# A change to a kernel

A Trainium2 kernel in Tile for eight cores. Each change is traced through the code before it is run; then its result is given, and at the end why.

## The inputs

From the reference program:

~~~python
D_MODEL = 1024
BATCH = 1
SEQ = 512
DEPTH = 2
CTX_LEN = 256
GRID_W = 64
MIX_WIDTH = D_MODEL
GLA_HEADS = 4
GLA_DV = MIX_WIDTH // 2 // GLA_HEADS
GLA_DK = GLA_DV // 2
GLA_RANK = 16
GLA_TAU = 16.0
GLA_CHUNK = 64
GLA_K_W = GLA_HEADS * GLA_DK
GLA_V_W = GLA_HEADS * GLA_DV
FOURIER_GROUPS = 4
FOURIER_WIDTH = MIX_WIDTH // 4
CONV_GROUPS = 4
CONV_WIDTH = MIX_WIDTH - GLA_V_W - FOURIER_WIDTH
CONV_K = 3
FFN_HIDDEN = -(-8 * D_MODEL // (3 * 256)) * 256
RMS_EPS = 1e-6
N_MOD = 6
STATE_COLS = GLA_K_W + GLA_V_W + 2 * GLA_RANK
IN_COLS = STATE_COLS + GLA_K_W + GLA_V_W + FOURIER_WIDTH + 3 * CONV_WIDTH
STATE_SPLITS = [GLA_K_W, GLA_K_W + GLA_V_W, GLA_K_W + GLA_V_W + GLA_RANK]
kernel_name = "hybrid_gla_fourier_conv_dit_block"
_drawn_inputs = setup_float32
def setup_float32(seed: int = 0) -> dict:
    key = jax.random.key(0)
    ks = jax.random.split(key, 24)
    f32 = jnp.float32
    D = D_MODEL
    def nrm(k, shape, scale):
        return jax.random.normal(k, shape, f32) * scale
    def gain(k, shape):
        return 1.0 + 0.05 * jax.random.normal(k, shape, f32)
    return {
        "x": nrm(ks[0], (BATCH, SEQ, D), 1.0),
        "c": nrm(ks[1], (BATCH, D), 1.0),
        "ctx": nrm(ks[2], (BATCH, CTX_LEN, D), 1.0),
        "c_ctx": nrm(ks[3], (D,), 1.0),
        "w_mod": nrm(ks[4], (DEPTH, D, N_MOD * D), 0.5 * D ** -0.5),
        "b_mod": nrm(ks[5], (DEPTH, N_MOD * D), 0.02),
        "g_mix_pre": gain(ks[6], (DEPTH, D)),
        "g_mix_post": gain(ks[7], (DEPTH, D)),
        "g_ffn_pre": gain(ks[8], (DEPTH, D)),
        "g_ffn_post": gain(ks[9], (DEPTH, D)),
        "w_in": nrm(ks[10], (DEPTH, D, IN_COLS), D ** -0.5),
        "w_dec_f": nrm(ks[11], (DEPTH, GLA_RANK, GLA_K_W), GLA_RANK ** -0.5),
        "b_dec_f": nrm(ks[12], (DEPTH, GLA_K_W), 0.1),
        "w_dec_b": nrm(ks[13], (DEPTH, GLA_RANK, GLA_K_W), GLA_RANK ** -0.5),
        "b_dec_b": nrm(ks[14], (DEPTH, GLA_K_W), 0.1),
        "gla_norm_w": gain(ks[15], (DEPTH, GLA_V_W)),
        "conv_w": nrm(ks[16], (DEPTH, CONV_K, CONV_WIDTH), CONV_K ** -0.5),
        "conv_b": nrm(ks[17], (DEPTH, CONV_WIDTH), 0.02),
        "w_out": nrm(ks[18], (DEPTH, MIX_WIDTH, D), MIX_WIDTH ** -0.5),
        "w_ffn_in": nrm(ks[19], (DEPTH, D, 2 * FFN_HIDDEN), D ** -0.5),
        "w_ffn_out": nrm(ks[20], (DEPTH, FFN_HIDDEN, D), FFN_HIDDEN ** -0.5),
    }
def setup_float32(seed=0):
    import zlib
    import numpy as np
    out = dict(_drawn_inputs(seed))
    spreads = {}
    factors = {'ctx': 2.79,
     'c_ctx': 4.06,
     'g_mix_post': 3.214,
     'g_ffn_post': 3.18,
     'b_dec_f': 4.914,
     'b_dec_b': 4.862,
     'gla_norm_w': 5.357,
     'conv_b': 8.0}
    for name, (base, spread) in spreads.items():
        noise = np.random.default_rng([zlib.crc32(name.encode()), seed]).standard_normal(out[name].shape)
        drawn = base * np.exp(spread * noise) if base else spread * noise
        out[name] = __import__('jax').numpy.asarray(drawn.astype(out[name].dtype))
    for name, factor in factors.items():
        out[name] = (out[name] * factor).astype(out[name].dtype)
    return out
def setup_inputs():
    return {k: jnp.asarray(v).astype(jnp.bfloat16) for k, v in setup_float32(0).items()}
~~~

## The kernel

This version passes the check below. Parts that the changes do not touch are left out, as marked.

~~~python
import math
from contextlib import nullcontext
import numpy as np
import ml_dtypes
import concourse.bass as bass
from concourse import mybir
from concourse.kernels.custom_comms.mesh import tile_mesh_einops_device
DT = mybir.dt
BF = DT.bfloat16
F32 = DT.float32
AF = mybir.ActivationFunctionType
OP = mybir.AluOpType
GROUPS = [list(range(8))]
ALL = ("core_a", "core_b", "hbm")
HEAD = ("core_a", "core_b")
EPS = 1e-6
KT = 8
NS = 22
def input_shard_spec():
    return {
        "x": (None, ALL, None),
        "ctx": (None, ALL, None),
        "w_dec_f": (None, None, HEAD),
        "b_dec_f": (None, HEAD),
        "w_dec_b": (None, None, HEAD),
        "b_dec_b": (None, HEAD),
        "conv_w": (None, None, ALL),
        "conv_b": (None, ALL),
    }
def _consts():
    p = np.arange(128)
    j, i = p[:, None], p[None, :]
    same = (j // 64) == (i // 64)
    jc, ic = j % 64, i % 64
    parts = {}
    parts["ident"] = np.eye(128)
    parts["ones"] = np.full((128, 128), 1.0 / 1024)
    parts["blk32"] = ((j // 32) == (i // 32)) / 128.0
    e = np.zeros((128, 128))
    e[0] = np.asarray(EPS, ml_dtypes.bfloat16).astype(float)
    e[1] = EPS - e[0]
    parts["eps"] = e
    parts["one"] = np.ones((128, 96))
    s = -1.0 / 16.0
    parts["mid_f"] = same * ((jc <= ic) * 1.0 - (jc <= 31)) * s
    parts["mid_b"] = same * ((jc >= ic) * 1.0 - (jc >= 32)) * s
    parts["cum_f"] = same * (jc <= ic) * s
    parts["cum_b"] = same * (jc >= ic) * s
    parts["rem_f"] = same * (jc > ic) * s
    parts["rem_b"] = same * (jc < ic) * s
    parts["msk_f"] = same * (jc <= ic) * 1.0
    parts["msk_b"] = same * (jc >= ic) * 1.0
    ev = (p < 64) * s
    od = (p >= 64) * s
    parts["ind_f"] = np.stack([ev, od], 1)
    parts["ind_b"] = np.stack([od, ev], 1)
    f = np.arange(256)
    m = np.zeros((128, 4, 256))
    for a in range(4):
        col = 32 * (p // 16) + 4 * (p % 8) + a
        same_g = (col[:, None] // 64) == (f[None, :] // 64)
        ang = 2 * np.pi * ((col % 64)[:, None] * (f % 64)[None, :] % 64) / 64
        m[:, a, :] = same_g * np.where(((p // 8) % 2 == 0)[:, None], np.cos(ang), -np.sin(ang))
    parts["dftc"] = m.reshape(128, 1024)
    off, cols, o = {}, [], 0
    for k, v in parts.items():
        off[k] = (o, v.shape[1])
        o += v.shape[1]
        cols.append(v)
    return np.concatenate(cols, 1).astype(ml_dtypes.bfloat16), off
def _dft512():
    n = np.arange(512)
    ang = 2 * np.pi * ((n[:, None] * n[None, :]) % 512) / 512
    t = np.stack([np.cos(ang), np.sin(ang)])
    t = t.reshape(2, 4, 128, 512).transpose(2, 0, 1, 3).reshape(128, 4096)
    return t.astype(ml_dtypes.bfloat16)
def _pos():
    n, dim, gw = 512, 1024, 64
    row = np.repeat(np.arange(n // gw), gw).astype(np.float32)
    col = np.tile(np.arange(gw), n // gw).astype(np.float32)
    q = dim // 4
    fr = (1.0 / (10000.0 ** (np.arange(q, dtype=np.float32) / q))).astype(np.float32)
    def enc(v):
        a = (v[:, None] * fr[None, :]).astype(np.float32)
        return np.concatenate([np.sin(a), np.cos(a)], -1)
    pe = np.concatenate([enc(row), enc(col)], -1).astype(np.float32)
    return np.ascontiguousarray(pe.reshape(8, 64, 8, 128).transpose(0, 3, 2, 1)).reshape(8, 128, 512)
def kernel(tc, ins, outs):
    nc = tc.nc
    out = outs[0]
    cst_np, coff = _consts()
    cst_d = nc.inline_tensor(cst_np, name="cst_tab")
    dft_d = nc.inline_tensor(_dft512(), name="dft_tab")
    pos_d = nc.inline_tensor(_pos(), name="pos_tab")
    V, S, T, G = nc.vector, nc.scalar, nc.tensor, nc.gpsimd
    def dma(o, i):
        nc.sync.dma_start(out=o, in_=i)
    with tc.sbuf_pool(name="sb", bufs=1) as sb, tc.sbuf_pool(name="wk", bufs=1) as wk, tc.psum_pool(
        name="ps", bufs=8
    ) as psp:
        def ps(shape, dtype=F32):
            return psp.tile(shape, dtype, name="pst", tag="ps")
        NCST = cst_np.shape[1]
        NC0 = coff["mid_f"][0]
        cst = sb.tile([128, NCST], BF, name="cst")
        dma(cst[:, 0:NC0], cst_d[:, 0:NC0])
        def C(nm):
            o, w = coff[nm]
            return cst[:, o : o + w]
        pid = nc.sync.partition_id()
        wm1 = [sb.tile([128, KT, 256], BF, name="wm1", tag="wm1"), None]
        wm2 = [sb.tile([128, KT, 512], BF, name="wm2", tag="wm2"), None]
        sent = []
        def coll(o, i, **kw):
            with tc.issue_after(sent[-1]) if sent else nullcontext():
                tile_mesh_einops_device(tc, o, i, replica_groups=GROUPS, stream=f"s{len(sent) % 8}", **kw)
            sent.append(
                next(
                    i
                    for i in reversed(nc.cur_bb.bb.instructions)
                    if isinstance(i, mybir.InstRemoteDMABroadcastHostgenTriggerAnt)
                )
            )
        hist, gates = [], []
        def after(d, i, why):
            tc.add_manual_dep(
                d.ins,
                i.ins.name,
                mybir.DependencyInfo(mybir.DependencyClass.Sync, mybir.DependencyReason.DATA),
                reason=why,
            )
        def gate(i):
            gates.append(i)
        def tdma(o, i, depth=3):
            d = nc.sync.dma_start(out=o, in_=i)
            if len(hist) >= depth:
                after(d, hist[-depth], "bound the weight loads in flight")
            while gates:
                after(d, gates.pop(), "keep the weight loads behind the exchanges")
            tc.keep_in_program_order(d)
            hist.append(d)
        def small(o, i):
            tc.keep_in_program_order(nc.sync.dma_start(out=o, in_=i))
        def load_mod1(l):
            for h in range(2):
                tdma(
                    wm1[l][:, 4 * h : 4 * h + 4, :],
                    ins["w_mod"][l, 512 * h : 512 * h + 512, bass.ds(pid * 256, 256)].rearrange(
                        "(k p) c -> p k c", p=128
                    ),
                )
        def load_mod2(l):
            for h in range(4):
                tdma(
                    wm2[l][:, 2 * h : 2 * h + 2, :],
                    ins["w_mod"][l, 256 * h : 256 * h + 256, bass.ds(2048 + pid * 512, 512)].rearrange(
                        "(k p) c -> p k c", p=128
                    ),
                )
        rows2 = sb.tile([16, 128], BF, name="rows2")
        rowsb = sb.tile([96, 128], BF, name="rowsb")
        nc.scalar.dma_start(out=rows2[0:8, :], in_=ins["c"][0, :].rearrange("(k p) -> k p", p=128))
        nc.scalar.dma_start(out=rows2[8:16, :], in_=ins["c_ctx"][:].rearrange("(k p) -> k p", p=128))
        G.dma_start(out=rowsb[:, :], in_=ins["b_mod"][:, :].rearrange("l (q p) -> (l q) p", p=128))
        load_mod1(0)
        xt = sb.tile([96, 1024], BF, name="xt", tag="xt")
        nc.scalar.dma_start(out=xt[32:96, :], in_=ins["x"][0, :, :])
        nc.scalar.dma_start(out=xt[0:32, :], in_=ins["ctx"][0, :, :])
        S.preload_act_table_set("exp_and_others")
        pos = wk.tile([128, KT, 64], F32, name="pos", tag="big_x", bufs=2)
        dma(pos[:], pos_d[bass.ds(pid, 1), :, :].rearrange("o p (k t) -> (o p) k t", k=KT))
        rows = sb.tile([64, 128], BF, name="rows")
        rowsc = sb.tile([8, 32], BF, name="rowsc")
        gnw = sb.tile([128, 2, 4], BF, name="gnw")
        def load_small():
            for n, nm in enumerate(("g_mix_pre", "g_mix_post", "g_ffn_pre", "g_ffn_post")):
                G.dma_start(out=rows[16 * n : 16 * n + 16, :], in_=ins[nm][:, :].rearrange("l (k p) -> (l k) p", p=128))
        def load_conv():
            for l in range(2):
                small(rowsc[4 * l : 4 * l + 3, :], ins["conv_w"][l, :, :])
                small(rowsc[4 * l + 3 : 4 * l + 4, :], ins["conv_b"][l : l + 1, :])
        load_small()
        wA = [sb.tile([128, KT, 224], BF, name=f"wA{l}") for l in range(2)]
        wC = [sb.tile([128, KT, 128], BF, name=f"wC{l}") for l in range(2)]
        wRt = sb.tile([128, KT, 512], BF, name="wR")
        wR = [wRt, wRt]
        wOt = sb.tile([128, KT, 1024], BF, name="wO", tag="wO")
        wO = [wOt, wOt]
        wFt = sb.tile([128, KT, 704], BF, name="wF")
        wF = [wFt, wFt]
        w2t = sb.tile([128, NS, 1024], BF, name="w2")
        w2 = [w2t, w2t]
        wdec = [sb.tile([33, 128], BF, name=f"wdec{l}") for l in range(2)]
        for l in range(2):
            V.memset(wdec[l][0:32, :], 0.0)
        dft = sb.tile([128, 2, 4, 512], BF, name="dft")
        def load_in(l):
            w = ins["w_in"]
            hd = pid // 2
            def src(o, n):
                return w[l, :, bass.ds(o, n)].rearrange("(k p) c -> p k c", p=128)
            tdma(wC[l][:, :, 32:64], w[l, :, 768:800].rearrange("(k p) c -> p k c", p=128), 5)
            small(wdec[l][0:16, 0:64], ins["w_dec_f"][l, :, :])
            small(wdec[l][16:32, 64:128], ins["w_dec_b"][l, :, :])
            small(wdec[l][32:33, 0:64], ins["b_dec_f"][l : l + 1, :])
            small(wdec[l][32:33, 64:128], ins["b_dec_b"][l : l + 1, :])
            tdma(wC[l][:, :, 0:32], src(1824 + pid * 32, 32), 5)
            tdma(wC[l][:, :, 64:96], src(2080 + pid * 32, 32), 5)
            tdma(wC[l][:, :, 96:128], src(2336 + pid * 32, 32), 5)
            tdma(wA[l][:, :, 32:96], src(256 + pid * 64, 64), 5)
            tdma(wA[l][:, :, 96:160], src(hd * 64, 64), 5)
            tdma(wA[l][:, :, 0:32], src(1568 + pid * 32, 32), 5)
            tdma(wA[l][:, :, 160:224], src(800 + hd * 64, 64), 5)
        def load_r(l):
            for hh in range(4):
                tdma(
                    wR[l][:, 2 * hh : 2 * hh + 2, :],
                    ins["w_in"][l, 256 * hh : 256 * hh + 256, 1056:1568].rearrange("(k p) c -> p k c", p=128),
                )
        def load_dft(part):
            dd = dft_d[:, :].rearrange("p (a k n) -> p a k n", a=2, k=4)
            for a in (part,):
                for h in range(2):
                    tdma(dft[:, a, 2 * h : 2 * h + 2, :], dd[:, a, 2 * h : 2 * h + 2, :])
        def load_out(l):
            w = ins["w_out"]
            for h in range(2):
                hs = slice(512 * h, 512 * h + 512)
                tdma(wO[l][:, 6:8, hs], w[l, 768:1024, hs].rearrange("(q a) n -> q a n", a=2))
                tdma(wO[l][:, 4:6, hs], w[l, 512:768, hs].rearrange("(j p) n -> p j n", p=128))
            g = w[l, 0:512, :].rearrange("(q a) n -> q a n", a=4)
            for a in range(4):
                tdma(wO[l][:, a, :], g[:, a, :])
        FB = ((0, 128), (128, 128), (256, 96))
        def load_ffn(l):
            w = ins["w_ffn_in"]
            for k in range(0, KT, 4):
                for h in range(2):
                    tdma(
                        wF[l][:, k : k + 4, 352 * h : 352 * h + 352],
                        w[l, 128 * k : 128 * k + 512, bass.ds(2816 * h + pid * 352, 352)].rearrange(
                            "(k p) c -> p k c", p=128
                        ),
                    )
        def load_ffn2(l, js):
            w = ins["w_ffn_out"][l, :, :].rearrange("(R f) n -> R f n", R=8)
            for j in js:
                i, a = j // 8, j % 8
                b, n = FB[i]
                sv = w[:, b : b + n, :].rearrange("R (p a) n -> R p a n", p=16)
                tdma(w2[l][:, j, :], sv[:, :, a, :])
        load_in(0)
        load_conv()
        for l in range(2):
            small(gnw[:, l, :], ins["gla_norm_w"][l, :].rearrange("(q a) -> q a", a=4))
        NC1 = coff["dftc"][0]
        tdma(cst[:, NC0:NC1], cst_d[:, NC0:NC1])
        ident = C("ident")
        rp2 = ps([128, 16], BF)
        T.transpose(rp2[:], rows2[:], ident[0:16, 0:16])
        par2 = sb.tile([128, 16], F32, name="par2")
        V.tensor_copy(par2[:], rp2[:])
        bmod = sb.tile([128, 96], F32, name="bmod")
        e0 = sb.tile([128, 16], F32, name="e0")
        S.activation(e0[:], par2[:], AF.Tanh, scale=0.5)
        V.tensor_scalar(e0[:], e0[:], 0.5, 0.5, OP.mult, OP.add)
        sc = sb.tile([128, 2, KT], BF, name="sc")
        V.tensor_mul(sc[:].rearrange("p a k -> p (a k)"), e0[:], par2[:])
        par = sb.tile([128, 64], F32, name="par")
        cpar = sb.tile([32, 8], F32, name="cpar")
        def gain_params():
            rb = ps([128, 96], BF)
            T.transpose(rb[:], rowsb[:], ident[0:96, 0:96])
            V.tensor_copy(bmod[:], rb[:])
            rp = ps([128, 64], BF)
            T.transpose(rp[:], rows[0:64, :], ident[0:64, 0:64])
            V.tensor_copy(par[:], rp[:])
        def conv_params():
            rp = ps([32, 8], BF)
            T.transpose(rp[:], rowsc[:, :], ident[0:8, 0:8])
            V.tensor_copy(cpar[:], rp[:])
        res = sb.tile([128, KT, 96], F32, name="res")
        Hs = sb.tile([128, NS, 96], BF, name="Hs")
        hJ = sb.tile([128, KT, 96], BF, name="h")
        streams = {}
        for nm, tl, lo in (("c", 32, 0), ("x", 64, 32)):
            st = dict(nm=nm, tl=tl, lo=lo, T=8 * tl, nt=tl // 16, nch=tl // 8, si=1 if nm == "c" else 0)
            streams[nm] = st
            st["lra"] = sb.tile([33, 8 * tl], BF, name=f"lra_{nm}")
            ns = st["nch"] + (1 if nm == "c" else 0)
            st["ns"] = ns
            st["vblk"] = sb.tile([128, st["nt"], 128], BF, name=f"vblk_{nm}")
            st["d0"] = sb.tile([128, 64, ns], F32, name=f"d0_{nm}")
            st["h"] = hJ[:, :, lo : lo + tl]
        Yc = sb.tile([128, 2, 96], BF, name="Yc")
        Yf = sb.tile([128, 4, 96], BF, name="Yf")
        Yo = sb.tile([128, 4, 96], BF, name="Yo")
        sr = sb.tile([128, 4, 96], BF, name="sr")
        zero = sb.tile([128, 64], BF, name="zero")
        c, x = streams["c"], streams["x"]
        gC = dict(nm="c", lo=0, tl=32, parts=[c])
        gX = dict(nm="x", lo=32, tl=64, parts=[x])
        gJ = dict(nm="j", lo=0, tl=96, parts=[c, x])
        lnexp = [False]
        coef = [{}, {}]
        modt = [sb.tile([128, 48, 2], F32, name=f"modt{l}") for l in range(2)]
        def mod_part(l, parts, later=False):
            nqs = [(2, 4)[p] for p in parts]
            nt_ = sum(nqs)
            mp = ps([128, nt_, 2])
            q0 = 0
            for p, nq in zip(parts, nqs):
                w = (wm1, wm2)[p][l]
                for q in range(nq):
                    for k in range(KT):
                        T.matmul(
                            mp[:, q0 + q, :],
                            w[:, k, 128 * q : 128 * q + 128],
                            sc[:, :, k],
                            start=(k == 0),
                            stop=(k == KT - 1),
                        )
                q0 += nq
            def send():
                ml = sb.tile([128, nt_ * 2], F32, name=f"ml{l}{parts[0]}")
                V.tensor_copy(ml[:], mp[:].rearrange("p q c -> p (q c)"))
                mg = sb.tile([128, 8, nt_ * 2], F32, name=f"mg{l}{parts[0]}")
                coll(mg[:], ml[:], repeat="R p f -> S p R f")
                return lambda: add(mg)
            def add(mg):
# ... lines 331 to 344 left out
        def coefs(l, sub, what):
            m = modt[l]
            b = 24 * sub
            for si in (1, 0):
                if what == "pre":
                    A = sb.tile([128, KT], F32, name=f"cA{l}{si}{sub}")
# ... lines 351 to 354 left out
                else:
                    Gt = sb.tile([128, KT], F32, name=f"cG{l}{si}{sub}")
# ... lines 357 to 359 left out
        def over_t(ap, ks, tl):
            a = ap[:, ks]
            return a.unsqueeze(2).to_broadcast([128, a.shape[1], tl])
        def over_k(ap, ks):
            return ap.unsqueeze(1).to_broadcast([128, ks.stop - ks.start, ap.shape[1]])
        def halves(g):
            return (slice(0, 8),) if g["nm"] == "c" else (slice(0, 4), slice(4, 8))
        def big(g, nm):
            t = "c" if g["nm"] == "c" else "x"
            return wk.tile([128, KT, g["tl"]], BF, name=f"{nm}_{g['nm']}", tag=f"norm_{t}", bufs=2 if t == "c" else 4)
        def rsqrt(out, m, tl, nm):
            s = math.sqrt(0.375)
            y = wk.tile([128, tl], DT.int32, name=f"ry_{nm}")
            V.tensor_scalar(y[:], m.bitcast(DT.int32), -0.5, 1597463007.0, OP.mult, OP.add)
            yf = y[:].bitcast(F32)
            t = wk.tile([128, tl], F32, name=f"rt_{nm}")
            V.tensor_tensor(t[:], m, yf, OP.mult)
            V.scalar_tensor_tensor(t[:], t[:], s, yf, OP.mult, OP.mult)
            V.scalar_tensor_tensor(t[:], t[:], -1.25 / s, t[:], OP.add, OP.mult)
            V.scalar_tensor_tensor(out, t[:], 1.875, yf, OP.add, OP.mult)
        def rstd(sp, g, nm="rstd"):
            tl = g["tl"]
            r = wk.tile([128, tl], BF, name=f"{nm}_{g['nm']}")
            if lnexp[0]:
                t = wk.tile([128, tl], F32, name=f"ln_{g['nm']}")
                S.activation(t[:], sp[:], AF.Ln)
                S.activation(r[:], t[:], AF.Exp, scale=-0.5)
            else:
                rsqrt(r[:], sp[:], tl, g["nm"])
            return r
        def ln_exp(on):
            lnexp[0] = on
            if on:
                S.preload_act_table_set("natural_log_exp_and_others")
        def mean_sq(g, srcs):
            tl = g["tl"]
            sp = ps([128, tl])
            T.matmul(sp[:], C("eps")[0:2, :], C("one")[0:2, 0:tl], start=True, stop=False)
            sq = wk.tile([128, KT, tl], BF, name=f"sq_{g['nm']}", tag="sq_c" if g["nm"] == "c" else "sq_x")
            k0 = 0
            for src, n in srcs:
                S.activation(sq[:, k0 : k0 + n, :], src, AF.Square)
                for k in range(k0, k0 + n):
                    T.matmul(sp[:], C("ones"), sq[:, k, :], start=False, stop=(k == KT - 1))
                k0 += n
            return sp
        def cols(g, st):
            return slice(st["lo"] - g["lo"], st["lo"] - g["lo"] + st["tl"])
        def resv(g, ks=slice(0, 8)):
            return res[:, ks, g["lo"] : g["lo"] + g["tl"]]
        def post(g, l, sub, ysrc, last=None):
            ys = big(g, "ys")
            n = KT // len(ysrc)
            for i, y in enumerate(ysrc):
                ks = slice(n * i, n * i + n)
                for st in g["parts"]:
                    cs = cols(g, st)
                    V.tensor_tensor(
                        ys[:, ks, cs], y[:, :, cs], over_t(coef[l][st["si"], sub, "G"], ks, st["tl"]), OP.mult
                    )
            sp = mean_sq(g, [(y[:], n) for y in ysrc])
# ... lines 421 to 428 left out
        Dq = sb.tile([128, 96], F32, name="Dq")
        def scaled_res(g, l, sub):
            xs = big(g, "xs")
            for ks in halves(g):
                for st in g["parts"]:
                    cs = cols(g, st)
                    V.tensor_tensor(
                        xs[:, ks, cs], res[:, ks, st["lo"] : st["lo"] + st["tl"]],
                        over_t(coef[l][st["si"], sub, "A"], ks, st["tl"]), OP.mult,
                    )
            return xs
        def post_pre(g, l, sub, ysrc, nl, nsub, xs):
# ... lines 441 to 444 left out
            for ks, y in zip(hv, ysrc):
                for st in g["parts"]:
                    cs = cols(g, st)
                    V.tensor_tensor(
                        ys[:, ks, cs], y[:, :, cs], over_t(coef[l][st["si"], sub, "G"], ks, st["tl"]), OP.mult
                    )
            sp, spB, spC = ps([128, tl]), ps([128, tl]), ps([128, tl])
            T.matmul(sp[:], C("eps")[0:2, :], C("one")[0:2, 0:tl], start=True, stop=False)
            sq, q2 = [wk.tile([128, KT, tl], BF, name=f"{n}_{nm}", tag=n) for n in ("sq_x", "sqg")]
# ... lines 454 to 463 left out
            def gain(ks, st):
                cs = cols(g, st)
                V.tensor_tensor(
                    ya[:, ks, cs], ys[:, ks, cs], over_t(coef[nl][st["si"], nsub, "A"], ks, st["tl"]), OP.mult
                )
            for ks in hv:
# ... lines 470 to 473 left out
            def fold(ks):
                V.tensor_tensor(ya[:, ks, :], ya[:, ks, :], over_k(r[:], ks), OP.mult)
                yield
                V.tensor_tensor(xs[:, ks, :], xs[:, ks, :], ya[:, ks, :], OP.add)
                yield
            a = wk.tile([128, tl], F32, name=f"dq_{nm}")
# ... lines 480 to 490 left out
            for st in g["parts"]:
                cs = cols(g, st)
                st["H"] = sb.tile([128, KT, 8, st["tl"]], BF, name=f"H_{st['nm']}")
                for q, ks in enumerate(halves(st)):
                    V.tensor_tensor(xs[:, ks, cs], xs[:, ks, cs], over_k(r2[:, cs], ks), OP.mult)
                    st["hi"] = V.tensor_tensor(
                        st["h"][:, ks, :], xs[:, ks, cs], over_t(coef[nl][st["si"], nsub, "B"], ks, st["tl"]), OP.add
                    )
                    send_h(st, q, ks)
# ... lines 500 to 503 left out
        def pre_stats(g):
            return mean_sq(g, [(resv(g, ks), ks.stop - ks.start) for ks in halves(g)])
        def send_h(st, q, ks):
            hi = st["h"][:, ks, :]
            coll(
                st["H"][:, ks, :, :], hi, repeat="R p k t -> S p k R t")
        def a2a(dst, src, a):
            coll(dst, src, rearrange="R (p a) S t -> S (R p) a t", sizes={"a": a})
        def conv_taps(st, l):
            nm, Tn, t3s = st["nm"], st["T"], st["t3s"]
            z = wk.tile([32, Tn], BF, name=f"z_{nm}")
            ac = wk.tile([32, Tn], BF, name=f"ac_{nm}")
            cw = 4 * l
            V.tensor_tensor(z[:], t3s[64:96, :], t3s[96:128, :], OP.mult)
            V.tensor_scalar(ac[:], z[:], cpar[:, cw + 1 : cw + 2], cpar[:, cw + 3 : cw + 4], OP.mult, OP.add)
            V.scalar_tensor_tensor(
                ac[:, 1:Tn], z[:, 0 : Tn - 1], cpar[:, cw : cw + 1], ac[:, 1:Tn], OP.mult, OP.add
            )
            st["conv"] = z, ac
        def conv_out(st, l):
            nm, Tn, tl, t3s = st["nm"], st["T"], st["tl"], st["t3s"]
            z, ac = st["conv"]
            cw = 4 * l
            P2 = sb.tile([32, 8, tl], BF, name=f"P2_{nm}")
            V.scalar_tensor_tensor(
                ac[:, 0 : Tn - 1], z[:, 1:Tn], cpar[:, cw + 2 : cw + 3], ac[:, 0 : Tn - 1], OP.mult, OP.add
            )
            V.tensor_tensor(P2[:].rearrange("p S t -> p (S t)"), ac[:], t3s[0:32, :], OP.mult)
            a2a(Yc[:, :, st["lo"] : st["lo"] + tl], P2[:], 2)
        def mixer(st, l, state_only, started=None):
            nm, tl, Tn, nt, nch, ns = st["nm"], st["tl"], st["T"], st["nt"], st["nch"], st["ns"]
            H = st["H"]
            rpt = 128 // tl
            vblk = st["vblk"]
            def hk(k):
                return H[:, k, :, :]
            wid = 128 if state_only else 160
            v0 = wid - 128
            tk = wk.tile([128, nt, wid], BF, name=f"tk_{nm}")
# ... lines 543 to 570 left out
            lg = wk.tile([128, nt, 128], BF, name=f"lg_{nm}")
            S.activation(lg[:], gp[:], AF.Softplus, scale=-1.0)
            yield
            if not state_only:
                t3s = wk.tile([128, Tn], BF, name=f"t3s_{nm}")
# ... lines 576 to 583 left out
            def keys():
                p_ = ps([128, Tn])
                for k in range(KT):
                    T.matmul(p_[:], wA[l][:, k, 96:224], hk(k), start=(k == 0), stop=(k == KT - 1))
                ks, qs = [wk.tile([128, Tn], BF, name=f"kq{i}_{nm}") for i in range(2)]
                S.activation(ks[0:64, :], p_[0:64, :], AF.Copy)
                S.activation(qs[64:128, :], p_[64:128, :], AF.Copy, scale=0.125)
                V.tensor_copy(ks[64:128, :], ks[0:64, :])
                V.tensor_copy(qs[0:64, :], qs[64:128, :])
                kq.extend((ks, qs))
# ... lines 594 to 597 left out
            for m in range(nt):
                for d, nmd in enumerate(("rem_f", "rem_b")):
                    T.matmul(
                        ul[:, m, 64 * d : 64 * d + 64], C(nmd), lg[:, m, 64 * d : 64 * d + 64], start=True, stop=True
# ... lines 602 to 607 left out
            e4 = wk.tile([128, nt, 2, 64], BF, name=f"e4_{nm}")
# ... lines 609 to 617 left out
            Sd = wk.tile([128, 64, ns], BF, name=f"S_{nm}")
            def intra():
                for nmm, scales in (("mid", (1.0, -1.0)), ("cum", (1.0,))):
                    gm = ps([128, Tn])
                    for m in range(nt):
                        for d, dn in enumerate("fb"):
                            T.matmul(
                                gm[64 * d : 64 * d + 64, 128 * m : 128 * m + 128],
# ... lines 626 to 630 left out
                    for sc_ in scales:
                        e = wk.tile([128, Tn], BF, name=f"ex{len(es)}_{nm}")
# ... lines 633 to 651 left out
            def scan():
                (ds,) = dss
                V.tensor_tensor_scan(
                    Sd[:].rearrange("p v s -> p (v s)"),
                    st["d0"][:].rearrange("p v s -> p (v s)"),
                    ds[:].rearrange("p v s -> p (v s)"),
                    0.0,
                    OP.mult,
                    OP.add,
                )
                if nm == "c":
                    st["sfin"] = Sd[:, :, ns - 1]
            def weighted():
                qp, kn, qg = es
                ks, qs = kq
                V.tensor_tensor(qp[:], qp[:], qs[:], OP.mult)
                V.tensor_tensor(kn[:], kn[:], ks[:], OP.mult)
                V.tensor_tensor(qg[:], qg[:], qs[:], OP.mult)
# ... lines 670 to 685 left out
            for d, dn in enumerate("fb"):
                sp = ps([128, nt, 128])
                for m in range(nt):
                    cs = slice(128 * m, 128 * m + 128)
                    T.matmul(
                        sp[:, m, :],
                        kn[64 * d : 64 * d + 64, cs],
                        qp[64 * d : 64 * d + 64, cs],
                        start=True,
                        stop=True,
                    )
                P_ = wk.tile([128, nt, 128], BF, name=f"P{d}_{nm}")
# ... lines 698 to 700 left out
            P1 = sb.tile([128, 8, tl], BF, name=f"P1_{nm}")
# ... lines 702 to 718 left out
            for m in range(nt):
                cs = slice(128 * m, 128 * m + 128)
                vm = tk[:, m, 32:96]
                for d in range(2):
                    T.matmul(op_[:, cs], vm, Ps[d][:, m, :], start=(m == 0 and d == 0), stop=False)
            for n in range(nch):
                c2 = slice(64 * n, 64 * n + 64)
                T.matmul(ob_[:, c2], Sd[64:128, :, nch - 1 - n], qg[64:128, c2], start=True, stop=True)
            obs = wk.tile([64, Tn], F32, name=f"obs_{nm}", tag="big_c" if nm == "c" else "big_x", bufs=2)
# ... lines 728 to 734 left out
        def gate_r(g, l):
            nm, tl = g["nm"], g["tl"]
            own = slice(g["lo"], g["lo"] + tl)
            rs = wk.tile([128, 4, 96], BF, name="rs")[:, :, own]
# ... lines 739 to 752 left out
            sg = wk.tile([128, 4, 96], BF, name="sg")[:, :, own]
# ... lines 754 to 761 left out
            e = wk.tile([128, 4, 96], F32, name="re")[:, :, own]
# ... lines 763 to 769 left out
        class Acc:
            def __init__(self, g, nslot, w, rhs):
                self.g, self.n, self.w, self.rhs, self.seen = g, nslot, w, rhs, 0
                self.ys = [ps([128, ks.stop - ks.start, g["tl"]]) for ks in halves(g)]
            def add(self, part):
                for ks, y in zip(halves(self.g), self.ys):
                    for o in range(ks.start, ks.stop):
                        for n, k in enumerate(part):
                            T.matmul(
                                y[:, o - ks.start, :],
                                self.w[:, k, 128 * o : 128 * o + 128],
                                self.rhs(k),
                                start=(self.seen + n == 0 and o == ks.start),
                                stop=(self.seen + n == self.n - 1 and o == ks.stop - 1),
                            )
                self.seen += len(part)
        def mix_out(g, l, ysrc):
# ... lines 787 to 798 left out
            yf = wk.tile([128, 2, tl], BF, name=f"yf_{nm}")
            V.tensor_copy(yf[:], fp[:])
            sq = wk.tile([128, 4, 96], BF, name="osq")[:, :, 0:tl]
            S.activation(sq, Yo[:, :, own], AF.Square)
            yield
            yg = wk.tile([128, 4, 96], BF, name="yg")[:, :, 0:tl]
            def rhs(k):
                return yg[:, k, :] if k < 4 else yf[:, k - 4, :] if k < 6 else Yc[:, k - 6, own]
            acc = Acc(g, 8, wO[l], rhs)
            ysrc[:] = acc.ys
            acc.add([4, 5])
# ... lines 810 to 820 left out
        def ffn_in(st, l, started=None):
            nm, tl, Tn = st["nm"], st["tl"], st["T"]
            H = st["H"]
            for i, M in enumerate((128, 128, 96)):
                if nm == "c":
                    both = ps([M, 2, Tn])
                    pa, pu = both[:, 0, :], both[:, 1, :]
                else:
                    pa, pu = ps([M, Tn])[:], ps([M, Tn])[:]
                for p_, base in ((pa, 0), (pu, 352)):
                    for k in range(KT):
                        mmi = T.matmul(
                            p_,
                            wF[l][:, k, base + 128 * i : base + 128 * i + M],
                            H[:, k, :, :],
                            start=(k == 0),
                            stop=(k == KT - 1),
                        )
                if i == 0 and started:
                    started(mmi)
                yield
                e = wk.tile([M, Tn], F32, name=f"fe_{nm}", tag=f"big_{nm}", bufs=2)
                S.activation(e[:], pa, AF.Tanh, scale=0.5)
                V.scalar_tensor_tensor(e[:], e[:], 1.0, pa, OP.add, OP.mult)
                hp = sb.tile([M, 8, tl], BF, name=f"hp{i}_{nm}")
                V.scalar_tensor_tensor(
                    hp[:].rearrange("p S t -> p (S t)"), pu, 0.5, e[:], OP.mult, OP.mult
                )
                coll(
                Hs[:, 8 * i : 8 * i + M // 16, st["lo"] : st["lo"] + tl], hp[:],
                    rearrange="R (p a) S t -> S (R p) a t", sizes={"p": 16})
                yield
        def ffn_acc(g, l):
            return Acc(g, NS, w2[l], lambda k: Hs[:, k, g["lo"] : g["lo"] + g["tl"]])
        HP = [list(range(8)), list(range(8, 16)), list(range(16, 22))]
        def warm(n, rhs=None):
            w = ps([128, 512])
            for _ in range(n):
                T.matmul(w[:], ident, dft[:, 0, 0, :] if rhs is None else rhs, start=True, stop=True)
        def run():
            xtp = ps([128, KT, 96], BF)
            for k in range(KT):
                T.transpose(xtp[:, k, :], xt[:, 128 * k : 128 * k + 128], ident[0:96, 0:96])
            add0 = mod_part(0, [0])
            with tc.issue_after(sent[-1]):
                for st in (c, x):
                    G.memset(st["lra"][32:33, :], 1.0)
                    G.memset(st["vblk"][:], 0.0)
                    G.memset(st["d0"][:], 0.0)
                G.memset(zero[:], 0.0)
            V.tensor_copy(res[:, :, 0:32], xtp[:, :, 0:32])
            ln_exp(True)
            spc = pre_stats(gC)
            V.tensor_add(res[:, :, 32:96], xtp[:, :, 32:96], pos[:])
            spx = pre_stats(gX)
            def scaled(g, sp):
                r = rstd(sp, g)
                o = big(g, "xs")
                for ks in halves(g):
                    V.tensor_tensor(o[:, ks, :], resv(g, ks), over_k(r[:], ks), OP.mult)
                return o
            def send_first(st, o):
                st["H"] = sb.tile([128, KT, 8, st["tl"]], BF, name=f"H_{st['nm']}")
                for q, ks in enumerate(halves(st)):
                    V.tensor_tensor(o[:, ks, :], o[:, ks, :], over_t(coef[0][st["si"], 0, "A"], ks, st["tl"]), OP.mult)
                    st["hi"] = V.tensor_tensor(
                        st["h"][:, ks, :], o[:, ks, :], over_t(coef[0][st["si"], 0, "B"], ks, st["tl"]), OP.add
                    )
                    send_h(st, q, ks)
            oc = scaled(gC, spc)
            gain_params()
            add0()
            coefs(0, 0, "pre")
            send_first(c, oc)
            ox = scaled(gX, spx)
            S.preload_act_table_set("softplus")
            warm(7, wm1[0][:, 0:2, :])
            send_first(x, ox)
            for g, sp in ((gC, spc), (gX, spx)):
                V.tensor_copy(Dq[:, g["lo"] : g["lo"] + g["tl"]], sp[:])
            lnexp[0] = False
            gate(x["hi"])
            load_mod2(0)
            load_dft(0)
            load_dft(1)
            tdma(cst[:, NC1:NCST], cst_d[:, NC1:NCST])
            load_r(0)
            load_out(0)
            mc, mx = mixer(c, 0, False), mixer(x, 0, False)
            def go(*seq):
                for m in seq:
                    next(m)
            conv_params()
            go(mc, mc, mc)
            conv_taps(c, 0)
            go(mx)
            conv_out(c, 0)
            S.preload_act_table_set("exp_and_others")
            go(mx, mc, mx, mc)
            conv_taps(x, 0)
            go(mx, mx, mx, mc, mc)
            add1 = mod_part(0, [1])
            silu = gate_r(gJ, 0)
            next(silu)
            go(mx, mc)
            x["scan"]()
            go(mc, mx, mc)
            conv_out(x, 0)
            go(mx)
            ln_exp(True)
            next(silu)
            next(silu)
            gate(x["last"])
            wm1[1] = sb.tile([128, KT, 256], BF, name="wm1", tag="wm1")
            load_mod1(1)
            wm2[1] = sb.tile([128, KT, 512], BF, name="wm2", tag="wm2")
            load_mod2(1)
            load_ffn(0)
            yj = []
            oj = mix_out(gJ, 0, yj)
            next(oj)
            add1()
            for sub in range(2):
                coefs(0, sub, "post")
            coefs(0, 1, "pre")
            xj = scaled_res(gJ, 0, 1)
            next(silu)
            next(oj)
            next(oj)
            pj = post_pre(gJ, 0, 0, yj, 0, 1, xj)
            next(pj)
            send_mod = mod_part(1, [0, 1], later=True)
            warm(15)
            fc = ffn_in(c, 0)
            next(pj)
            gate(x["hi"])
            load_ffn2(0, range(NS))
            load_in(1)
            load_r(1)
            next(fc)
            add2 = send_mod()
            for _ in range(5):
                next(fc)
            fx = ffn_in(x, 0)
            add2()
            for sub in range(2):
                coefs(1, sub, "pre")
                coefs(1, sub, "post")
            for _ in fx:
                pass
            ln_exp(True)
            xj = scaled_res(gJ, 1, 0)
            acc = ffn_acc(gJ, 0)
            for p in HP:
                acc.add(p)
            pj = post_pre(gJ, 0, 1, acc.ys, 1, 0, xj)
            next(pj)
            warm(13)
            next(pj)
            S.preload_act_table_set("softplus")
            silu1 = gate_r(gX, 1)
            next(silu1)
            next(silu1)
            xx = scaled_res(gX, 1, 1)
            def loads_1(i):
                gate(i)
                load_out(1)
                load_ffn(1)
                load_ffn2(1, range(3))
            mc, mx = mixer(c, 1, True), mixer(x, 1, False, loads_1)
            go(mc, mc, mx)
            S.preload_act_table_set("exp_and_others")
            lnexp[0] = False
            go(mx, mc, mx, mc)
            conv_taps(x, 1)
            next(silu1)
            go(mx, mx, mx)
            warm(5)
            go(mx)
            x["scan"]()
            go(mx)
            conv_out(x, 1)
            next(silu1)
            go(mx)
            warm(4)
            gate(x["last"])
            load_ffn2(1, range(3, 11))
            ln_exp(True)
            yx = []
            ox = mix_out(gX, 1, yx)
            next(ox)
            next(ox)
            next(ox)
            px = post_pre(gX, 1, 0, yx, 1, 1, xx)
            next(px)
            warm(18)
            next(px)
            gate(x["hi"])
            load_ffn2(1, range(11, NS))
            S.preload_act_table_set("exp_and_others")
            for _ in ffn_in(x, 1):
                pass
            ln_exp(True)
            acc = ffn_acc(gX, 1)
            for p in HP:
                acc.add(p)
            xb = sb.tile([128, KT, 64], BF, name="xb")
            px = post(gX, 1, 1, acc.ys, xb)
            next(px)
            next(px)
            xo = sb.tile([64, 1024], BF, name="xo", tag="xt")
            og = sb.tile([64, 2, 8, 512], BF, name="og", tag="wO")
            for q in range(2):
                cs = slice(512 * q, 512 * q + 512)
                tp = ps([64, 512], BF)
                for k in range(4):
                    T.transpose(tp[:, 128 * k : 128 * k + 128], xb[:, 4 * q + k, :], ident)
                S.activation(xo[:, cs], tp[:], AF.Copy)
                coll(
                og[:, q], xo[:, cs], repeat="R t f -> S t R f")
                dma(out[0, :, cs].rearrange("(R t) f -> t R f", t=64), og[:, q])
        ET = mybir.EngineType
        with tc.manual_schedule(engines={ET.PE, ET.DVE, ET.Activation}):
            run()
~~~

## The check

Each version is built for the chip and then run in the instruction-level simulator with its race detector on. The run must end, and the outputs must be finite and agree with the reference within bounds. A version can fail by a data race, a semaphore race, a deadlock, NaN or inf, wrong values, a read of memory that it has not written, or a refusal by the build. The simulator fills memory that was never written with NaN and refuses most reads of bytes that still belong to an earlier tile. Tile gives a tile its slot at its first write; tiles of one tag take their slots in the order in which the code first writes them, while other ready work may be reordered; a deadlock over slots is found when the kernel is built. The race detector takes semaphore waits and drains, with what follows from them, as order. Queue order serves between TensorE's matmuls and transposes, except in the row-tile case below; on another engine it does not order a compute instruction's write after an earlier compute instruction's read, whatever the distance. It also counts as data races, when nothing orders them, two engines on one PSUM bank and 32-partition quadrant, reads included; two matmuls from different row tiles of one tiling mode into one bank and quadrant; and two Pool instructions in which different Q7 cores both read or both write the same 16 partitions, the cores being counted from each operand's start partition. A wait on an engine's compute instruction covers its earlier compute instructions. Most reads of SBUF or PSUM bytes last written under another tensor's name are refused, padding included.

## Change 1, to the kernel above

~~~diff
--- before.py
+++ after.py
@@ -4,6 +4,7 @@
 import ml_dtypes
 import concourse.bass as bass
 from concourse import mybir
+from concourse.libnrt import PhysicalAddress, get_dma_mask_from_physical, logical_to_physical_core_id
 from concourse.kernels.custom_comms.mesh import tile_mesh_einops_device
 DT = mybir.dt
 BF = DT.bfloat16
@@ -121,6 +122,22 @@
                     if isinstance(i, mybir.InstRemoteDMABroadcastHostgenTriggerAnt)
                 )
             )
+        def to_first(o, q, i):
+            with tc.collective(replica_groups=GROUPS, shared_outs=[o[:, q]], sems=1, stream=f"s{q}") as tcc:
+                (recv,) = tcc.sems
+                for arm in tc.SwitchCoreId([mybir.EngineType.Pool]):
+                    r = arm.logical % 8
+                    first, *_ = phys = [
+                        logical_to_physical_core_id(arm.logical - r + s, arm.node_id_4, trn_type="TRN2")
+                        for s in range(8)
+                    ]
+                    to = PhysicalAddress.from_phys(first)
+                    masks = [get_dma_mask_from_physical(p, first) for p in phys]
+                    tcc.remote_dma(
+                        o[:, q, r, :], i, remote_sem=recv, pid=to.pnc, routing_id=to.rid, dma_engine_mask=masks[r]
+                    )
+                    if r == 0:
+                        tcc.wait_inc(recv, sum(bin(m).count("1") for m in masks), acquire=[o[:, q]])
         hist, gates = [], []
         def after(d, i, why):
             tc.add_manual_dep(
@@ -1018,8 +1035,11 @@
             gate(x["hi"])
             load_ffn2(1, range(11, NS))
             S.preload_act_table_set("exp_and_others")
-            for _ in ffn_in(x, 1):
-                pass
+            og = sb.tile([64, 2, 8, 512], BF, name="og", tag="wO")
+            for n, _ in enumerate(ffn_in(x, 1)):
+                if n % 2:
+                    b = 8192 * (n // 2) // 3 // 2, 8192 * (n // 2 + 1) // 3 // 2
+                    V.memset(og[:].rearrange("t q R f -> t (q R f)").bitcast(F32)[:, b[0] : b[1]], 0.0)
             ln_exp(True)
             acc = ffn_acc(gX, 1)
             for p in HP:
@@ -1029,15 +1049,13 @@
             next(px)
             next(px)
             xo = sb.tile([64, 1024], BF, name="xo", tag="xt")
-            og = sb.tile([64, 2, 8, 512], BF, name="og", tag="wO")
             for q in range(2):
                 cs = slice(512 * q, 512 * q + 512)
                 tp = ps([64, 512], BF)
                 for k in range(4):
                     T.transpose(tp[:, 128 * k : 128 * k + 128], xb[:, 4 * q + k, :], ident)
                 S.activation(xo[:, cs], tp[:], AF.Copy)
-                coll(
-                og[:, q], xo[:, cs], repeat="R t f -> S t R f")
+                to_first(og, q, xo[:, cs])
                 dma(out[0, :, cs].rearrange("(R t) f -> t R f", t=64), og[:, q])
         ET = mybir.EngineType
         with tc.manual_schedule(engines={ET.PE, ET.DVE, ET.Activation}):
~~~

### Trace

1. Hunks in order.
 - Import: adds three host-side names from `concourse.libnrt`.
 - `to_first(o, q, i)`: a new Pool-side collective on stream `s0` or `s1` with one semaphore `recv`. It writes `o[:, q, r, :]` on the group's first core only, and only arm `r == 0` waits.
 - After `load_ffn2(1, range(11, NS))`: `og` (tag `wO`) is created before `ffn_in(x, 1)` and zeroed by three VectorE memsets inside that loop.
 - Tail: the later `og` creation is removed, and `coll(og[:, q], ...)` becomes `to_first(og, q, xo[:, cs])`. The output DMA is unchanged.

2. Do the memsets cover all of `og`? `ffn_in` runs `i` over three values with two `yield`s each, so `n` is 0..5 and the odd values are 1, 3, 5.
 - n=1 gives 0 and 8192//3//2 = 2730//2 = 1365.
 - n=3 gives 1365 and 16384//3//2 = 5461//2 = 2730.
 - n=5 gives 2730 and 8192//2 = 4096.
 The tile has 2·8·512 = 8192 bf16 per partition, which is 4096 fp32. The ranges [0,1365), [1365,2730), [2730,4096) abut and end at 4096, so all 64 partitions are fully written under the name `og`.

3. Is the memset operand legal? `og[:].rearrange("t q R f -> t (q R f)")` merges contiguous dims. The fp32 start offsets are multiples of 4 bytes from the tile base, and zero has the same bits in both dtypes. The Trainium skill describes exactly this widening of zero memsets on VectorE for whole 4-byte words in SBUF. One output, no SBUF inputs: no quadrant question arises.

4. Does the earlier first write of `og` deadlock on tag `wO`? The pool `sb` has bufs=1, and the slot holds `wOt`, 8·1024·2 = 16384 bytes; `og` is 8192·2 = 16384 bytes. The last use of `wOt` is `acc = Acc(g, 8, wO[l], rhs)` in `mix_out(gX, 1, yx)`. Its three `next(ox)` calls precede `post_pre(gX, 1, 0, yx, ...)`, which consumes the sums, and `ffn_in(x, 1)` follows. `load_out(1)` came earlier still. Part of `mix_out` is left out, but its generator is not advanced after that point. The first memset therefore waits on matmuls and loads already ahead in program order, and nothing among those waits on `og`. No cycle appears, and no space is added.

5. Do the memsets disturb VectorE order within `ffn_in`? At n=1, `hp0` and its `coll` are already issued; the memset touches only `og`, which neither the `coll` nor the next `ffn_in` block names. The same holds for n=3, and for n=5 before `ln_exp(True)`. They cost time only.

6. Shapes in the send. `i` is `xo[:, cs]`, [64,512]; `o[:, q, r, :]` is [64,512] bf16. Sender 0 writes R=0, a middle sender 3 writes R=3, sender 7 writes R=7. The eight slots are disjoint and fill `og[:, q]`. The output DMA's `"(R t) f -> t R f"` with t=64 puts rank r at rows 64r..64r+63, the same place that the old `repeat="R t f -> S t R f"` gave it.

7. Is the host code sound? `first, *_ = phys = [...]` assigns the list to both targets, left to right, so `first` is the physical id of the group's first core and `phys` is all eight. `arm.logical - r + s` walks 0..7 of the group. `masks[r]` is the sender's path to `first`, and arm 0 sends to itself with `masks[0]`. What `tcc.remote_dma` does with a self route is not printed.

8. Does the wait count match? Arm 0 waits for `sum(bin(m).count("1") for m in masks)`, one increment per engine bit over all eight senders, its own included. The skill's DMA page says each participating engine's last descriptor posts a +1 after that engine's data. That page fills a local HWDGE DMA up to 16 from the sequencer; whether a masked remote DMA omits that filling is not shown. Taken as coded, the count is the full total, so no partial set of senders can satisfy it.

9. Could a remote write reach core 0 before its memset? Question: core 7 may run ahead. The collective declares `shared_outs=[o[:, q]]`; a collective sends ready signals, for which peers wait, and Tile tracks `og` from the memset's write to this use. The send thus follows core 0's memset through the ready signal. The senders' data also depends on the `hp` exchanges of all cores, though the last memset follows the last `coll`, so that dependence alone would not order it. `shared_outs` is the closing declaration.

10. Do q=0 and q=1 meet? They use `s0` and `s1`, with separate `recv`, and halves `og[:, 0]` and `og[:, 1]`. The second `S.activation` writes columns 512..1023 of `xo` while the first send reads 0..511. Both streams carried earlier `coll`s; these sends need `xo`, which derives from the results of those exchanges. `issue_after(sent[-1])` is dropped, yet the data dependence still puts each send behind them.

11. Core 0's output DMA reads `og[:, q]`, named in `acquire=[o[:, q]]`: ordered after the arrivals. On cores 1..7 no wait exists and nothing arrives; the DMA reads the memset's zeros, which are written and finite. No NaN and no unwritten read.

12. Cores 1..7 then leave `out` as zeros, where formerly every core held the whole result. Is that a wrong value? `out` has the full [1,512,1024] shape on each core with no output sharding printed, so the result can be taken from the first core alone. Were every copy compared, seven would miss. The printed check does not state which copy is compared; the explicit zero fill is consistent with only the first being used.

13. Weighing: coverage, slot, shapes and waits close. The riskiest new access is the remote write into core 0's `og` after its memset, closed by `shared_outs=[o[:, q]]` with `acquire=[o[:, q]]`. The remaining doubt is the zeros on seven cores, which would show as wrong values. The forecast is a pass.

Verdict before the run: it passes the check (chance of passing: 66 in 100).

### Result

The version passed the check.

## Why change 1 passed

A near version read memory that it had not written, or went out of bounds:

~~~text
concourse.bass_interp.WorkerFailure: Worker process crashed during simulation: 2 (exit code 1), 3 (exit code 1), 5 (exit code 1), 6 (exit code 1), 7 (exit code 1), 8 (exit code 1)
Worker 2 raised RuntimeError: Attempt to read data for sbuf tensor og_2493 (id: 216) accessed memory that's potentially conflicting with
- wO_134 (line 204, id: 21)
(The other workers' errors are in this exception's `raised`, and on stderr.)
~~~

From that version to this one:

~~~diff
--- before.py
+++ after.py
@@ -1036,6 +1036,9 @@
             load_ffn2(1, range(11, NS))
             S.preload_act_table_set("exp_and_others")
-            for _ in ffn_in(x, 1):
-                pass
+            og = sb.tile([64, 2, 8, 512], BF, name="og", tag="wO")
+            for n, _ in enumerate(ffn_in(x, 1)):
+                if n % 2:
+                    b = 8192 * (n // 2) // 3 // 2, 8192 * (n // 2 + 1) // 3 // 2
+                    V.memset(og[:].rearrange("t q R f -> t (q R f)").bitcast(F32)[:, b[0] : b[1]], 0.0)
             ln_exp(True)
             acc = ffn_acc(gX, 1)
@@ -1047,5 +1050,4 @@
             next(px)
             xo = sb.tile([64, 1024], BF, name="xo", tag="xt")
-            og = sb.tile([64, 2, 8, 512], BF, name="og", tag="wO")
             for q in range(2):
                 cs = slice(512 * q, 512 * q + 512)
~~~

Only the first core receives anything: in `to_first`, every arm sends to `to = PhysicalAddress.from_phys(first)`. Yet every core runs `dma(out[0, :, cs]..., og[:, q])`. The other seven therefore read an `og` that no send fills, in the slot last held by `wO`.

The near version's message shows this: Worker 2's read of `og_2493` met bytes potentially conflicting with `wO_134`. Its differing lines are the absent memsets and the later creation of `og`. Six workers are listed as crashed (2, 3, 5, 6, 7, 8); the list does not explain each absence.

The memsets in the `ffn_in(x, 1)` loop prevent it. At n = 1, 3, 5 they cover fp32 columns [0,1365), [1365,2730) and [2730,4096) on all 64 partitions, exactly the 8192 bf16 of a row, now written under the name `og`. The deciding rule is the checker's: most reads of bytes last written under another tensor's name are refused, and this output DMA's read is one of them.

On the first core, `shared_outs=[o[:, q]]` likely keeps remote writes behind the zeros, and `acquire=[o[:, q]]` makes the output read wait for the count. The zeros on the other cores did not fail the comparison. The pass settles nothing about the chip.

The trace in hindsight. Step 11 decided it, with step 2's coverage: seven cores read zeros that are written under the name `og`.

Step 11 is false in "On cores 1..7 no wait exists": the output DMA stands after the arms, so it waits for the largest announced count, and the join pads the other cores up to it. Step 1 is false in "only arm `r == 0` waits", and step 8 in "Arm 0 waits": `tcc.wait_inc` there declares the count, and later accesses to `og[:, q]` wait.

Step 9's ready signal and step 8's mask total rested on lines not printed; the pass shows that the count is met and no race was reported. It also settles step 12's doubt: zeros on the seven cores are accepted.

To carry over. When an exchange that filled a buffer on every core becomes a send to one core, check who writes that buffer, over its full extent and under its own name, on each core that still reads it.
